# A change to a kernel

A Trainium2 kernel in raw Bass. Each change is traced through the code before it is run; then its result is given, and at the end why.

## The inputs

From the reference program:

~~~python
D_MODEL = 1024
BATCH = 1
SEQ = 256
DEPTH = 2
MEM_LEN = 256
EPS = 1e-6
D_FF = 2816
CONV_WIDTH = 3
CONV_CH = D_MODEL // 2
SWA_HEADS = 8
SWA_KV_HEADS = 2
SWA_HEAD_DIM = 64
WINDOW = 128
MOBA_HEADS = 8
MOBA_KV_HEADS = 4
MOBA_HEAD_DIM = D_MODEL // MOBA_HEADS
MOBA_BLOCK = 256
MOBA_TOPK = 3
MOBA_Q_CHUNK = 16
REL_BUCKETS = 32
REL_MAX_DIST = 128
REL_HEADS = SWA_HEADS
XA_HEADS = 4
XA_HEAD_DIM = 128
XA_W = XA_HEADS * XA_HEAD_DIM
N_EVEN = (DEPTH + 1) // 2
N_ODD = DEPTH // 2
SWA_Q_W = SWA_HEADS * SWA_HEAD_DIM
SWA_KV_W = SWA_KV_HEADS * SWA_HEAD_DIM
EVEN_IN = 3 * CONV_CH + SWA_Q_W + 2 * SWA_KV_W
EVEN_MIX = CONV_CH + SWA_Q_W
MOBA_Q_W = MOBA_HEADS * MOBA_HEAD_DIM
MOBA_KV_W = MOBA_KV_HEADS * MOBA_HEAD_DIM
ODD_IN = MOBA_Q_W + 2 * MOBA_KV_W
DEPTH_2 = 1
CHUNK = 64
D_PLE = 256
D_CONV = 512
CONV_WIDTH_2 = 31
N_HEADS_GLA = 4
D_GLA_K = 256
D_GLA_V = 512
HEAD_K = D_GLA_K // N_HEADS_GLA
HEAD_V = D_GLA_V // N_HEADS_GLA
GATE_RANK = 16
GATE_TAU = 16.0
def setup_inputs(seed=0):
    out = dict(first_inputs(seed))
    for name, value in second_inputs(seed + 1).items():
        if name != "x":
            out[name + "_2"] = value
    return out
def setup_inputs(seed=0):
    import zlib
    import numpy as np
    out = dict(_drawn_inputs(seed))
    spreads = {}
    factors = {'ffn1_norm': 3.516,
     'ev_sinks': 4.247,
     'xa_norm': 8.0,
     'mem_norm': 8.0,
     'ffn2_norm': 5.214,
     'conv_b_2': 3.878,
     'conv_ln_g_2': 3.096,
     'conv_ln_b_2': 8.0,
     'gate_b_2': 3.905,
     'gla_norm_2': 3.432,
     'ffn2_norm_2': 3.567,
     'ple_norm_2': 7.155}
    for name, (base, spread) in spreads.items():
        noise = np.random.default_rng([zlib.crc32(name.encode()), seed]).standard_normal(out[name].shape)
        drawn = base * np.exp(spread * noise) if base else spread * noise
        out[name] = __import__('jax').numpy.asarray(drawn.astype(out[name].dtype))
    for name, factor in factors.items():
        out[name] = (out[name] * factor).astype(out[name].dtype)
    return out
~~~

## The kernel

This version passes the check below. Parts that the changes do not touch are left out, as marked.

~~~python
from contextlib import ExitStack
import numpy as np
import concourse.bass as bass
from concourse import mybir
P = 128
T = 256
NT = T // P
D = 1024
KD = D // P
FF = 2816
UC = 256
NJ = FF // UC
HALF = 1024
# ... lines 14 to 25 left out
SPL = 6
LEAD = SPL - 1
EPS = 1e-6
MASKED = -1e38
ROWS, COLS, PAIRED, RANK, WIDE = "rows", "cols", "paired", "rank", "wide"
# ... lines 31 to 38 stand in the diff
F32R = mybir.dt.float32r
U32 = mybir.dt.uint32
ALU = mybir.AluOpType
ACT = mybir.ActivationFunctionType
AX = mybir.AxisListType
VECTORS, COL_OF, _at = [], {}, 0
for _input, _name, _n in (("ffn1_norm", "ffn1", 16), ("mem_norm", "mem", 8), ("mix_norm", "mix", 16),
# ... lines 46 to 57 stand in the diff
    large = 16 + (np.log(nf / np.float32(16)) / np.float32(np.log(8.0)) * np.float32(16)).astype(np.int32)
    b = np.where(d < 16, d, np.minimum(large, 31))
    return [int(np.argmax(b == n)) for n in range(32)] + [256]
def rows_of_vector(ap):
    dims = "abc"[:len(ap.shape)]
    flat = ap.rearrange(f"{' '.join(dims)} -> ({' '.join(dims)})") if len(dims) > 1 else ap
    return flat.rearrange("(r c) -> r c", c=P)
class Counter:
    def __init__(self, eng, sems):
        self.eng, self.sems, self.seen = eng, sems, {n: 0 for n in sems}
    def next(self, name, n=1):
        self.seen[name] += n
        self.eng.wait_ge(self.sems[name], self.seen[name])
    def skip(self, name, n):
        self.seen[name] += n
def build(nc, a, out):
# ... lines 74 to 148 left out
    with ExitStack() as ctx:
        def sb(name, shape, dt=F32):
            return ctx.enter_context(nc.sbuf_tensor(name, shape, dt))
        raw = sb("raw", [P, RAW, 2 * HALF])
        w_hi = sb("w_hi", [P, SPL, HALF], F32R)
        w_lo = sb("w_lo", [P, SPL, HALF], F32R)
        x = sb("x", [P, NT, D])
        xT = sb("xT", [P, KD, 2, T], F32R)
        xT_hi, xT_lo = xT[:, :, 0, :], xT[:, :, 1, :]
        yT_hi = sb("yT_hi", [P, KD, T], F32R)
        yT_lo = sb("yT_lo", [P, KD, T], F32R)
        memT_hi = sb("memT_hi", [P, KD, T], F32R)
        memT_lo = sb("memT_lo", [P, KD, T], F32R)
        hid_hi = sb("hid_hi", [P, 4, T], F32R)
        hid_lo = sb("hid_lo", [P, 4, T], F32R)
# ... lines 164 to 170 stand in the diff
        diag = sb("diag", [P, NT, P])
        scale_row = sb("scale_row", [P, T])
        small = sb("small", [P, 256])
        rank_w = sb("rank_w", [P, T])
        rank_x = sb("rank_x", [P, T])
        table = sb("table", [8, 32])
        spread = sb("spread", [8, 384])
        bank = ctx.enter_context(nc.psum_tensor("bank", [P, 8, 512], F32))
        mean_sq, rstd = small[:, 0:2], small[:, 2:4]
        both_gains = small[:, 212:220]
# ... lines 181 to 201 left out
        q_sb = arena[:, 6144:8192].rearrange("p (h t) -> p h t", t=T)
        k_sb = arena[:, 8192:9216].rearrange("p (h t) -> p h t", t=T)
# ... lines 204 to 210 stand in the diff
        conv_v = arena[:, 9472:9988].rearrange("p (n c) -> p n c", n=2)
# ... lines 212 to 218 stand in the diff
        g_q, g_k = arena[:, 3200:3712], arena[:, 3712:4224]
        g_v = arena[:, 4224:5248].rearrange("p (t d) -> p t d", t=NT)
        g_r = arena[:, 5248:6272].rearrange("p (t d) -> p t d", t=NT)
        g_z, g_l, g_cum = arena[:, 6272:6784], arena[:, 6784:7296], arena[:, 7296:7808]
# ... lines 223 to 229 stand in the diff
        low_mask, up_mask = arena[:, 12032:12160], arena[:, 12160:12288]
        state = bias[:, 0:3, :]
        reset = bias[:, 3, :]
        gla_gain = bias[:, 4:6, :].rearrange("p a c -> p (a c)")
        sq_c = arena[:, 0:1024].rearrange("p (n c) -> p n c", n=4)
        o_nat = arena[:, 9344:10368].rearrange("p (t d) -> p t d", t=NT)
# ... lines 236 to 259 stand in the diff
        def d_bank(t, n):
            return bank[:, 4 + 2 * t + n, :]
        def y_bank(t, half):
            return t if half else 4 + t
        def swa_y_bank(t, half):
            return t if half else 4 + 2 * t
        def raw_half(v):
            kind = units[v // 2][0]
            slot = raw[:, (v // 2) % RAW, :]
            hi, lo = w_hi[:, v % SPL, :], w_lo[:, v % SPL, :]
# ... lines 270 to 284 left out
        def _(sp):
# ... lines 286 to 318 left out
            while u < len(units):
                if done < len(ffns) and u == ffns[done][0]:
# ... lines 321 to 327 left out
                    if u == 0:
                        sp.dma_start(mem_in[:, :, :], a["mem"][0].rearrange("(t p) d -> p t d", p=P))\
                            .then_inc(sem["mem_loaded"], 16)
                        sp.dma_start(sink, a["ev_sinks"].to_broadcast([P, 8])).then_inc(sem["sinks_loaded"], 16)
                        sp.dma_start(gain_row[:, :], a["final_norm"].rearrange("(a n) -> a n", a=1).to_broadcast([P, D]))\
                            .then_inc(sem["gain_loaded"], 16)
                        sp.wait_ge(sem["rank_zero"], 1)
# ... lines 335 to 351 left out
            sp.wait_ge(sem["act_result"], 1)
            sp.dma_start(out_rows[:, 0, :], result[:, 0, :]).then_inc(sem["out_stored"], 16)
            sp.wait_ge(sem["dve_result"], 1)
# ... lines 355 to 357 left out
        def _(pool):
            pool.memset(ident[:, :], 0.0).then_inc(sem["pool_const"], 1)
            pool.memset(spread[:, :], MASKED).then_inc(sem["pool_const"], 1)
            pool.memset(unit_sq[:, :], 1.0).then_inc(sem["pool_const"], 1)
            pool.wait_ge(sem["pool_const"], 3)
            pool.affine_select(out=ident[:, :], in_=ident[:, :], compare_op=ALU.not_equal, fill=1.0, base=0,
                               pattern=[[-1, P]], channel_multiplier=1).then_inc(sem["pool_const"], 1)
            pool.memset(rank_w[:, :], 0.0).then_inc(sem["rank_zero"], 1)
# ... lines 366 to 368 left out
            for b in range(32):
                lo, hi = 256 - starts[b + 1], 256 - starts[b]
                last = pool.tensor_copy(spread[:, lo:hi], table[:, b:b + 1].to_broadcast([8, hi - lo]))
# ... lines 372 to 380 stand in the diff
            pool.wait_ge(sem["spread_shifted"], 16)
            by_distance = shift_dram[:, :, P - 1:P - 1 + T]
            pool.dma_start(bias[:, :, :], by_distance).then_inc(sem["bias_loaded"], 16)
            pool.wait_ge(sem["bias_loaded"], 16)
            pool.affine_select(out=bias[:, :, :], in_=bias[:, :, :], compare_op=ALU.is_gt, fill=MASKED, base=0,
                               pattern=[[0, 8], [1, T]], channel_multiplier=-1).then_inc(sem["bias_masked"], 1)
            pool.wait_ge(sem["scale_ready"], 2)
            for n, m in enumerate((conv_c[:, 0, :], conv_u, conv_c[:, 1, :], conv_u, conv_b[:, 0, :], conv_b[:, 1, :])):
                pool.wait_ge(sem["nat_sb"], (1, 2, 4, 5, 6, 7)[n])
                m = m.rearrange("p (s t) -> p s t", s=2)
                pool.tensor_tensor(m, m, scale_row[:, None, :].to_broadcast([P, 2, T]), ALU.mult)\
                    .then_inc(sem["scaled"], 1)
            pool.wait_ge(sem["max_ready"], 6)
            pool.dma_start(bias[:, :, :], by_distance).then_inc(sem["bias_loaded"], 16)
            pool.wait_ge(sem["half_done"], 2 * ffns[3][0] + 16)
            made = 0
            def constant(ins):
                nonlocal made
                made += 1
                ins.then_inc(sem["gla_const"], 1)
                pool.wait_ge(sem["gla_const"], made)
# ... lines 402 to 410 left out
            g = CONV_GROUP
            constant(pool.tensor_tensor(one_of_group[:, :], ident[:, 0:g], ident[:, g:2 * g], ALU.add))
            for n in range(2, P // g):
                constant(pool.tensor_tensor(one_of_group[:, :], one_of_group[:, :], ident[:, n * g:(n + 1) * g], ALU.add))
# ... lines 415 to 425 stand in the diff
                m = glu[:, 2 * n:2 * n + 2, PAD:PAD + T]
                pool.tensor_tensor(m, m, scale_row[:, None, :].to_broadcast([P, 2, T]), ALU.mult)\
                    .then_inc(sem["scaled"], 1)
            pool.wait_ge(sem["first_guess"], 1)
            done = 0
            def step(ins):
                nonlocal done
                done += 1
                ins.then_inc(sem["pool_root"], 1)
                if done < POOL_ROOT_STEPS:
                    pool.wait_ge(sem["pool_root"], done)
# ... lines 437 to 449 left out
        def _(act):
            c = Counter(act, sem)
            v_next = [0]
            def split(i=None, v=None):
                v = v_next[0] if v is None else v
                if v >= n_half:
                    return
                slot = (v // 2) % RAW
                if v % 2 == 0:
                    need = landed[v // 2]
                    act.wait_ge(raw_ready[slot], need if i is None else need + 16 * LOOP_HALVES // 2 // RAW * i)
                if v >= SPL:
                    need = v - SPL + 1
                    act.wait_ge(sem["half_done"], need if i is None else need + LOOP_HALVES * i)
                src, hi, _ = raw_half(v)
                act.activation(hi, src, ACT.Copy).then_inc(sem["hi_ready"], 1)
                if i is None:
                    v_next[0] += 1
            def splits(n):
                for _ in range(n):
                    split()
# ... lines 471 to 498 left out
            def ffn_step(f, j, i=None, after_sums=None, after_hidden=None):
# ... lines 500 to 504 left out
                def gate_low():
                    act.wait_ge(sem["half_done"], plus(g_half + 2, LOOP_HALVES))
                    act.activation(gate_part[:, :, :], bank[:, 0:2, T:2 * T], ACT.Copy).then_inc(sem["gate_part_ready"], 1)
                def up_low():
                    act.wait_ge(sem["half_done"], plus(g_half + 4, LOOP_HALVES))
                    act.activation(up_part[:, :, :], bank[:, 2:4, T:2 * T], ACT.Copy).then_inc(sem["up_part_ready"], 1)
# ... lines 511 to 533 left out
                act.activation(hid_hi[:, 2 * jb:2 * jb + 2, :], hidden[:, jb, :].rearrange("p (s t) -> p s t", s=2),
                               ACT.Copy).then_inc(sem["hidden_hi_ready"], 1)
# ... lines 536 to 578 left out
            def evac(n, dst, b, func=ACT.Copy, src=None):
                act.wait_ge(sem["half_done"], n)
                src = bank[:, b, :] if src is None else src
                act.activation(dst, src, func).then_inc(sem["nat_sb"], 1)
            def evac_nat(n, dst, b, func=ACT.Copy):
# ... lines 584 to 586 left out
                last.then_inc(sem["nat_sb"], 1)
            def evac_rows(n, dst, b, scaled=True):
                for t in range(NT):
# ... lines 590 to 593 left out
                    act.activation(dst[:, t, :], bank[:, b + t, :], ACT.Copy, scale=rstd[:, t:t + 1] if scaled else 1.0)\
                        .then_inc(sem["nat_sb"], 1)
            def halves(m):
                return m.rearrange("p (s t) -> p s t", s=2)
            def evac_q(n, b):
                act.wait_ge(sem["half_done"], n)
                act.activation(q_sb[:, 2 * b:2 * b + 2, :], halves(bank[:, b, :]), ACT.Copy).then_inc(sem["q_ready"], 1)
# ... lines 601 to 621 left out
            def y_hi(n_banks, dst):
                for n in range(n_banks):
                    c.next("out_psum")
                    d, s = dst(n)
                    act.activation(d, s, ACT.Copy).then_inc(sem["y_hi_ready"], 1)
            for name, n, at in VECTORS[0:2]:
                act.dma_start(col_rows[at:at + n, 0, :], rows_of_vector(a[name])).then_inc(sem["first_gains_loaded"], 16)
            with nc.allow_non_contiguous_dma(reason="32 x 8 table"):
                act.dma_start(table[:, :], a["rel_bias"].rearrange("b h -> h b")).then_inc(sem["table_loaded"], 16)
            def first_split(v, ks, name):
                src, hi, _ = raw_half(v)
                act.activation(hi[:, ks, :], src[:, ks, :], ACT.Copy).then_inc(sem[name], 1)
# ... lines 634 to 671 left out
            last.then_inc(sem["nat_sb"], 1)
# ... lines 673 to 680 left out
            act.wait_ge(sem["conv_v_ready"], 1)
# ... lines 682 to 690 left out
            for n in range(2):
                act.wait_ge(sem["conv_ready"], n + 1)
                act.activation(yT_hi[:, 2 * n:2 * n + 2, :], halves(conv_y[:, n, :]), ACT.Copy).then_inc(sem["y_hi_ready"], 1)
# ... lines 694 to 743 left out
            def second_squares():
# ... lines 745 to 749 left out
                act.dma_start(gla_gain, a["gla_norm_2"].to_broadcast([P, 512])).then_inc(sem["gla_gain_loaded"], 16)
# ... lines 751 to 756 left out
            act.activation(g_l, g_l, ACT.Exp).then_inc(sem["act_step"], 1)
            c.next("act_step")
            act.activation(g_l, g_l, ACT.Ln, bias=1.0).then_inc(sem["act_step"], 1)
            c.next("act_step")
            splits(2)
            c.next("decays")
            act.activation(e_pos, g_cum, ACT.Exp, scale=1.0 / 16)
            act.activation(e_neg, g_cum, ACT.Exp, scale=-1.0 / 16).then_inc(sem["act_step"], 1)
            c.next("act_step")
            c.next("decays")
# ... lines 767 to 807 stand in the diff
            for pair in (slice(0, 2), slice(2, 4)):
                c.next("ln_ready")
                for n in range(pair.start, pair.stop):
                    g, b = COL_OF["ln_g_2"] + n, COL_OF["ln_b_2"] + n
                    last = act.activation(conv_acc[:, n, :], centred[:, n, :], ACT.Silu, scale=cols[:, g:g + 1],
                                          bias=cols[:, b:b + 1])
                last.then_inc(sem["act_step"], 1)
                c.next("act_step")
                act.activation(yT_hi[:, pair, :], conv_acc[:, pair, :], ACT.Copy).then_inc(sem["y_hi_ready"], 1)
# ... lines 817 to 822 left out
            def gate(t, c0, c1):
                act.activation(ple_gate[:, t, c0:c1], bank[:, 2 * t + c0 // 512, c0 % 512:c0 % 512 + c1 - c0], ACT.Sigmoid,
                               scale=rstd[:, t:t + 1]).then_inc(sem["gate_ready"], 1)
            def square(t, c0, c1, part):
                act.wait_ge(sem["gate_added"], part + 1)
                act.activation(squares[:, t, c0:c1], x[:, t, c0:c1], ACT.Square, scale=1.0 / 32,
                               accum_out=final_sq[:, part:part + 1]).then_inc(sem["final_sq_ready"], 1)
# ... lines 830 to 843 left out
            act.wait_ge(sem["with_gain"], 2)
            act.wait_ge(sem["pool_root"], POOL_ROOT_STEPS)
            act.activation(result[:, 0, :], result[:, 0, :], ACT.Copy, scale=final_rstd[:, 0:1])\
                .then_inc(sem["act_result"], 1)
            act.wait_ge(sem["final_rstd_ready"], 1)
            act.activation(result[:, 1, 0:512], result[:, 1, 0:512], ACT.Copy, scale=final_rstd[:, 1:2])\
                .then_inc(sem["act_result"], 1)
            act.wait_ge(sem["act_result"], 2)
            act.dma_start(out_rows[:, 1, 0:512], result[:, 1, 0:512]).then_inc(sem["out_stored"], 16)
        @block.vector
        def _(dve):
            c = Counter(dve, sem)
            v_next = [0]
            def link(ins, name="dve_step"):
                ins.then_inc(sem[name], 1)
                c.next(name)
            def split(i=None, v=None):
                v = v_next[0] if v is None else v
                if v >= n_half:
                    return
                dve.wait_ge(sem["hi_ready"], v + 1 if i is None else v + 1 + LOOP_HALVES * i)
                src, hi, lo = raw_half(v)
                dve.tensor_tensor(lo, src, hi.bitcast(F32), ALU.subtract).then_inc(sem["lo_ready"], 1)
                if i is None:
                    v_next[0] += 1
            def splits(n):
                for _ in range(n):
                    split()
# ... lines 872 to 931 left out
            def scaled(n, dst, b):
                dve.wait_ge(sem["half_done"], n)
                dve.tensor_tensor(dst, halves(bank[:, b, :]), scale_row[:, None, :].to_broadcast([P, 2, T]), ALU.mult)\
                    .then_inc(sem["proj_sb"], 1)
# ... lines 936 to 945 left out
            def ffn_step(f, j, i=None, after_hidden=None, late=False):
# ... lines 947 to 953 left out
                def gate_sum():
                    dve.wait_ge(sem["gate_part_ready"], plus(f.j0 + j + 1, 2))
                    dve.tensor_tensor(gate, bank[:, 0:2, 0:T], gate_part[:, :, :], ALU.add).then_inc(sem["gate_summed"], 1)
                def up_sum():
                    dve.wait_ge(sem["up_part_ready"], plus(f.j0 + j + 1, 2))
                    dve.tensor_tensor(up, bank[:, 2:4, 0:T], up_part[:, :, :], ALU.add).then_inc(sem["up_summed"], 1)
# ... lines 960 to 1036 left out
            def halves(m):
                return m.rearrange("p (s t) -> p s t", s=2)
# ... lines 1039 to 1081 left out
            def y_lo(n_banks, dst):
                for n in range(n_banks):
                    c.next("y_hi_ready")
                    lo, src, hi = dst(n)
                    dve.tensor_tensor(lo, src, hi.bitcast(F32), ALU.subtract).then_inc(sem["y_lo_ready"], 1)
            def memory_rstd():
                c.next("mean_sq", 2)
                rsqrt(mem_rstd, mem_sq, small[:, 4:6], small[:, 6:8], done="mem_rstd_ready")
            def vector_columns():
# ... lines 1091 to 1097 stand in the diff
                dve.wait_ge(sem[hi_name], n)
                src, hi, lo = raw_half(v)
                dve.tensor_tensor(lo[:, ks, :], src[:, ks, :], hi[:, ks, :].bitcast(F32), ALU.subtract)\
                    .then_inc(sem[lo_name], 1)
            early, late = slice(0, 4), slice(4, KD)
            xT_los(COL_OF["ffn1"], xT_hi, xT_lo, ks=range(2))
            first_split(0, early, "first_hi_ready", 1, "first_lo_ready")
            xT_los(COL_OF["ffn1"], xT_hi, xT_lo, ks=range(2, 4))
# ... lines 1106 to 1128 left out
            def conv_product(n):
                dve.wait_ge(sem["scaled"], 2 * n + 2)
# ... lines 1131 to 1147 left out
            dve.wait_ge(sem["bias_masked"], 1)
# ... lines 1149 to 1170 left out
            for n in range(2):
                dve.wait_ge(sem["scaled"], 5 + n)
                dve.tensor_tensor(conv_y[:, n, :], conv_y[:, n, :], conv_b[:, n, :], ALU.mult)\
                    .then_inc(sem["conv_ready"], 1)
# ... lines 1175 to 1235 left out
            norm(COL_OF["ffn2"] + KD, scale=1.0, n_done=end)
# ... lines 1237 to 1240 left out
            norm(COL_OF["mix_2"], scale=0.5, n_done=end)
# ... lines 1242 to 1244 left out
            scale_copy(7)
            dve.wait_ge(sem["half_done"], v + 2)
# ... lines 1247 to 1252 stand in the diff
            for i in range(2):
                g = COL_OF["gate_b_2"] + i
                link(dve.tensor_scalar(g_z[:, i * T:(i + 1) * T], bank[:, 7, i * T:(i + 1) * T], cols[:, g:g + 1],
                                       None, ALU.add))
            link(dve.scalar_tensor_tensor(g_l, g_z, -1.0, g_z, ALU.mult, ALU.min), "decays")
            c.next("act_step", 2)
            link(dve.scalar_tensor_tensor(g_z, g_z, 0.0, g_l, ALU.min, ALU.subtract))
            dve.tensor_tensor_scan(g_cum[:, 0:T], reset, g_z[:, 0:T], 0.0, ALU.mult, ALU.add)
            link(dve.tensor_tensor_scan(g_cum[:, T:2 * T], reset, g_z[:, T:2 * T], 0.0, ALU.mult, ALU.add), "decays")
# ... lines 1262 to 1267 left out
            scaled(v + 6, halves(g_k), 3)
            dve.wait_ge(sem["proj_sb"], P1 + 3)
            c.next("act_step")
            dve.scalar_tensor_tensor(q_dec, g_q, 0.125, e_pos, ALU.mult, ALU.mult)
# ... lines 1272 to 1274 left out
            dve.tensor_tensor(k_pos, g_k, e_pos, ALU.mult).then_inc(sem["gla_operands"], 1)
            scaled(v + 10, sig_b[:, 0:2, :], 2)
# ... lines 1277 to 1294 stand in the diff
                    dst = score[:, h, :].rearrange("p (n t) -> p n t", n=4)
# ... lines 1296 to 1314 stand in the diff
                s = slice(i * P, (i + 1) * P)
                link(dve.scalar_tensor_tensor(state[:, 1, s], state[:, 0, s], decay[:, 4 * i + 1:4 * i + 2],
                                              bank[:, 7, s], ALU.mult, ALU.add))
            for i in range(2):
                s = slice(i * P, (i + 1) * P)
                last = dve.scalar_tensor_tensor(state[:, 2, s], state[:, 1, s], decay[:, 4 * i + 2:4 * i + 3],
                                                bank[:, 6, T + i * P:T + (i + 1) * P], ALU.mult, ALU.add)
# ... lines 1322 to 1324 left out
            def gate_gain(n):
                dve.wait_ge(sem["nat_sb"], NAT_BEFORE_2 + 7 + n)
                part = slice(n * T, (n + 1) * T)
# ... lines 1328 to 1345 stand in the diff
                rs = o_rstd[:, 4 * h:4 * h + 4].rearrange("p (t i) -> p t i", t=2)[:, :, :, None]
                link(dve.tensor_tensor(by_head[:, h], src, rs.to_broadcast([P, 2, 2, P]), ALU.mult))
            gate_gain(1)
# ... lines 1349 to 1355 stand in the diff
            c.next("mean_psum")
            dve.tensor_tensor(centred[:, :, :], conv_acc[:, :, :], bank[:, 1, None, 0:T].to_broadcast([P, 4, T]),
                              ALU.subtract).then_inc(sem["var_in"], 1)
            split()
            c.next("var_psum")
            square, y, u = k_end[:, 0:T], k_end[:, T:2 * T], e_end[:, T:2 * T]
            link(dve.tensor_scalar(square, bank[:, 2, 0:T], EPS, None, ALU.add))
            link(dve.tensor_scalar(u.bitcast(U32), square.bitcast(U32), 1, None, ALU.logical_shift_right))
            link(dve.tensor_scalar(y.bitcast(U32), u.bitcast(U32), -1.0, float(0x5F3759DF), ALU.mult, ALU.add))
# ... lines 1365 to 1388 left out
            def gated(t, c0, c1, part):
                gate = ple_gate[:, t, c0:c1]
                dve.wait_ge(sem["gate_ready"], part + 1)
                link(dve.tensor_tensor(gate, gate, d_bank(t, c0 // 512)[:, c0 % 512:c0 % 512 + c1 - c0], ALU.mult))
                dve.tensor_tensor(x[:, t, c0:c1], x[:, t, c0:c1], gate, ALU.add).then_inc(sem["gate_added"], 1)
            def with_gain(t, c0, c1, part):
                dve.wait_ge(sem["gate_added"], part + 1)
                dve.scalar_tensor_tensor(result[:, t, c0:c1], x[:, t, c0:c1], -ROOT_SCALE, gain_row[:, c0:c1],
                                         ALU.mult, ALU.mult)\
                    .then_inc(sem["with_gain"], 1)
            def root(base, last):
# ... lines 1400 to 1407 left out
                dve.wait_ge(sem["with_gain"], 5)
# ... lines 1409 to 1416 left out
            dve.wait_ge(sem["final_sq_ready"], 2)
            link(dve.scalar_tensor_tensor(square, final_sq[:, 0:1], EPS, final_sq[:, 1:2], ALU.add, ALU.add))
            link(dve.tensor_scalar(u.bitcast(U32), square.bitcast(U32), 1, None, ALU.logical_shift_right))
            dve.tensor_scalar(y.bitcast(U32), u.bitcast(U32), -1.0, float(0x5F3759DF), ALU.mult, ALU.add)\
                .then_inc(sem["first_guess"], 1)
# ... lines 1422 to 1427 left out
            dve.wait_ge(sem["final_sq_ready"], 4)
            link(dve.scalar_tensor_tensor(base, final_sq[:, 2:3], EPS, final_sq[:, 3:4], ALU.add, ALU.add))
            dve.wait_ge(sem["final_sq_ready"], 5)
            root(base, final_sq[:, 4:5])
            dve.tensor_scalar(result[:, 1, 512:D], result[:, 1, 512:D], final_rstd[:, 1:2], None, ALU.mult)\
                .then_inc(sem["dve_result"], 1)
        @block.tensor
        def _(pe):
# ... lines 1436 to 1475 left out
            def wide_product(v, b, k):
                hi, lo = w_cols(v, k)
# ... lines 1478 to 1652 left out
            def transpose_probs(groups):
                for g, (t, heads, nk) in enumerate(groups):
# ... lines 1655 to 1657 left out
                    for blk in range(4):
                        last = pe.transpose(bank[:, PROBT_BANK[g], blk * P:(blk + 1) * P],
                                            prob[:, g, blk * P:(blk + 1) * P], ident[:, :])
                    last.then_inc(sem["probT_psum"], 1)
            def values(groups, v_of, out_of, last_of):
                for g, (t, heads, nk) in enumerate(groups):
                    c.next("probT_odd" if g % 2 else "probT_even")
                    for n, h in enumerate(heads):
# ... lines 1666 to 1668 left out
                                             start=kb == 0, stop=kb == nk // P - 1)
                        if (t, h) in last_of:
# ... lines 1671 to 1683 stand in the diff
                pe.wait_ge(sem["up_summed"], 6 + part)
                for k in range(4 * part, 4 * part + 4):
                    for t in range(NT):
                        at = (k % 2) * T + t * P
                        last = pe.transpose(bank[:, 2 + k % 4 // 2, at:at + P], mem_in[:, t, k * P:(k + 1) * P], ident[:, :])
                    if k % 2:
                        last.then_inc(sem["xT_psum"], 1)
            def transpose_p():
# ... lines 1692 to 1696 left out
                last.then_inc(sem["out_psum"], 1)
# ... lines 1698 to 1700 left out
            pe.wait_ge(sem["pool_const"], 4)
# ... lines 1702 to 1838 left out
            for banks, (k, q) in zip(SCORE_BANKS, ((k_neg, q_dec), (k_pos, q_neg))):
                c.next("gla_operands")
                for tt in range(NT):
                    for i in range(2):
                        at = (2 * tt + i) * P
# ... lines 1844 to 1846 left out
                last.then_inc(sem["gla_scores"], 1)
            c.next("gla_operands")
            c.next("nat_sb", 3)
            for tt in range(NT):
                for i in range(2):
                    last = pe.transpose(bank[:, 4, (2 * tt + i) * P:(2 * tt + i + 1) * P],
                                        k_end[:, i * T + tt * P:i * T + (tt + 1) * P], ident[:, :])
            last.then_inc(sem["k_nat_psum"], 1)
            c.next("proj_sb", 2)
            wide_rows(1, X)
            c.next("proj_sb")
# ... lines 1858 to 1879 stand in the diff
            for ch in (0, 2, 1):
                tt, r = ch // 2, ch % 2
                for h in range(2):
                    for i in range(2):
                        head = 2 * i + h
                        at = (2 * tt + i) * P if r == 0 else i * P
                        last = pe.matmul(bank[64 * h:64 * h + 64, 6 + r, at:at + P],
# ... lines 1887 to 1893 stand in the diff
                    at = (2 * tt + i) * P
                    for h in range(2):
                        head = 2 * i + h
                        pe.matmul(bank[:, OUT_BANKS[h], at:at + P], score[:, h, at:at + P],
                                  g_v[:, tt, head * P:(head + 1) * P], start=at == 0, stop=False, skip_group_check=True)
            for tt, chunks in ((1, (2, 3)), (0, (1,))):
                for i in range(2):
                    at = (2 * tt + i) * P
                    for ch in chunks:
                        r = ch % 2
                        for h in range(2):
                            last = pe.matmul(bank[64 * r:64 * r + 64, OUT_BANKS[h], at:at + P],
                                             q_dec[64 * h:64 * h + 64, i * T + ch * 64:i * T + ch * 64 + 64],
# ... lines 1907 to 1918 stand in the diff
                for tt in range(NT):
                    at = (head % 2) * T + tt * P
                    last = pe.transpose(bank[:, OUT_BANKS[head // 2], at:at + P], o_nat[:, tt, head * P:(head + 1) * P],
# ... lines 1922 to 1934 stand in the diff
            for n in range(4):
                last = pe.matmul(bank[:, 2, 0:T], ones, sq_c[:, n, :], start=n == 0, stop=n == 3)
            last.then_inc(sem["var_psum"], 1)
            for tile in (5, 6, 7):
                row_half(take(), d_bank, Y, tile, False, False)
            c.next("y_lo_ready")
            for tile in (0, 1):
                row_half(take(), d_bank, Y, tile, False, False)
            c.next("y_lo_ready")
# ... lines 1944 to 1988 left out
~~~

## The check

Each version is built for the chip and then run in the instruction-level simulator with its race detector on. The run must end, and the outputs must be finite and agree with the reference within bounds. A version can fail by a data race, a semaphore race, a deadlock, NaN or inf, wrong values, a read of memory that it has not written, or a refusal by the build. The simulator fills memory that was never written with NaN and refuses most reads of bytes that still belong to an earlier tile.

## Change 1, to the kernel above

~~~diff
--- before.py
+++ after.py
@@ -31,8 +31,11 @@
 GATE_RANK = 16
 CONV_TAPS = 31
 CONV_GROUP = 32
-CONV_BANKS = (0, 1, 2, 3)
-FOLD_BANK = (None, 5, 5, 0)
+CONV_STRIPS = P // CONV_GROUP
+CONV_STEPS = 8
+CONV_BANK = (0, 1, 2, 3)
+GLU_WIDTH = 288
+STRIP = 256 + CONV_STEPS - 1
 SCORE_BANKS = ((6, 7), (0, 3))
 OUT_BANKS = (6, 7)
 F32 = mybir.dt.float32
@@ -46,12 +49,13 @@
                           ("xa_norm", "xa", 16), ("ffn2_norm", "ffn2", 16), ("ffn1_norm_2", "ffn1_2", 8),
                           ("mix_norm_2", "mix_2", 8), ("ffn2_norm_2", "ffn2_2", 8), ("ple_norm_2", "ple_2", 8),
                           ("ev_conv_w", "conv_w", 12), ("conv_b_2", "conv_b_2", 4), ("conv_ln_g_2", "ln_g_2", 4),
-                          ("conv_ln_b_2", "ln_b_2", 4), ("conv_w_2", "conv_w_2", 124), ("gate_b_2", "gate_b_2", 2)):
+                          ("conv_ln_b_2", "ln_b_2", 4), ("conv_w_2", "conv_w_2", 128), ("gate_b_2", "gate_b_2", 2)):
     VECTORS.append((_input, _n, _at))
     COL_OF[_name] = _at
     _at += _n
 N_COLS = _at
 FIRST_COLS = 24
+GAIN_AT = 264
 def bucket_starts():
     d = np.arange(256)
     nf = np.maximum(d, 1).astype(np.float32)
@@ -164,7 +168,7 @@
         arena = sb("arena", [P, 12288])
         bias = sb("bias", [P, 8, T])
         gain_row = sb("gain_row", [P, D])
-        cols = sb("cols", [P, 256])
+        cols = sb("cols", [P, 260])
         ident = sb("ident", [P, P])
         unit_sq = sb("unit_sq", [P, P])
         one_of_group = sb("one_of_group", [P, CONV_GROUP])
@@ -204,7 +208,7 @@
         v_sb = arena[:, 9216:10240].rearrange("p (t d) -> p t d", t=NT)
         mem_k = arena[:, 10240:11264].rearrange("p (h t) -> p h t", t=T)
         mem_v = arena[:, 11264:12288].rearrange("p (t d) -> p t d", t=NT)
-        col_rows = arena[:, 2176:2432].rearrange("p (a c) -> p a c", a=2)
+        col_rows = arena[:, 2176:2560].rearrange("p (a c) -> p a c", a=3)
         swa_k, swa_v = k_sb[:, 0, :], arena[:, 9216:9472].rearrange("p (t d) -> p t d", t=NT)
         conv_c = arena[:, 7168:8192].rearrange("p (n c) -> p n c", n=2)
         conv_u = arena[:, 8448:8960]
@@ -212,7 +216,7 @@
         conv_b = arena[:, 10240:11264].rearrange("p (n c) -> p n c", n=2)
         conv_y = arena[:, 11264:12288].rearrange("p (n c) -> p n c", n=2)
         PAD = CONV_TAPS - 1
-        glu = arena[:, 0:4 * (T + PAD)].rearrange("p (n c) -> p n c", n=4)
+        glu = arena[:, 0:4 * GLU_WIDTH].rearrange("p (n c) -> p n c", n=4)
         conv_acc = arena[:, 1152:2176].rearrange("p (n c) -> p n c", n=4)
         sig_b = arena[:, 2176:3200].rearrange("p (n c) -> p n c", n=4)
         centred = arena[:, 2176:3200].rearrange("p (n c) -> p n c", n=4)
@@ -223,7 +227,7 @@
         e_pos, e_neg, e_end = arena[:, 7808:8320], arena[:, 8320:8832], arena[:, 8832:9344]
         q_dec, q_neg = g_z, g_l
         k_neg, k_pos, k_end = arena[:, 9344:9856], arena[:, 9856:10368], arena[:, 10368:10880]
-        k_nat = e_pos
+        k_nat = bias[:, 6:8, :].rearrange("p a c -> p (a c)")
         score = arena[:, 10880:11904].rearrange("p (h c) -> p h c", h=2)
         ones = arena[:, 11904:12032]
         ln_rstd = e_end[:, 0:T]
@@ -236,24 +240,25 @@
         p_in = arena[:, 6144:6656].rearrange("p (t c) -> p t c", t=NT)
         squares = arena[:, 7168:9216].rearrange("p (t d) -> p t d", t=NT)
         ple_gate = arena[:, 9216:11264].rearrange("p (t d) -> p t d", t=NT)
-        conv_part = arena[:, 2176:3200].rearrange("p (n c) -> p n c", n=4)
+        groups_of_pair = 2 * CONV_STRIPS
+        strips = [arena[:, at:at + groups_of_pair * STRIP].rearrange("p (g c) -> p g c", c=STRIP) for at in (7268, 2120)]
         def tap_weights(tile):
             m = (memT_lo if tile >= 2 else memT_hi)[:, :, :].rearrange("p k t -> p (k t)").bitcast(F32)
-            n = CONV_TAPS * CONV_GROUP
-            return m[:, (tile % 2) * n:(tile % 2 + 1) * n].rearrange("p (j c) -> p j c", c=CONV_GROUP)
+            return m[:, (tile % 2) * HALF:(tile % 2 + 1) * HALF].rearrange("p (j c) -> p j c", c=CONV_GROUP)
         spread_dram = nc.dram_tensor("spread_dram", [8, 384], F32).ap()
         shift_dram = nc.dram_tensor("shift_dram", [P, 8, 512], F32).ap()
+        glu_dram = nc.dram_tensor("glu_dram", [4 * P, GLU_WIDTH], F32).ap()
         names = """vectors_loaded first_gains_loaded first_gains_psum x_loaded x1_loaded first_part_loaded second_part_loaded first_hi_ready first_lo_ready mem_loaded table_loaded sinks_loaded gain_loaded rank_loaded
             p_loaded gla_gain_loaded spread_stored spread_shifted bias_loaded out_stored
-            pool_const spread_ready bias_masked gla_const rank_zero tap_diags
+            pool_const spread_ready bias_masked gla_const rank_zero rows_zero tap_diags
             vectors_psum cols_ready
             hi_ready lo_ready half_done
             residual mean_sq mem_rstd_ready mem_normed diag_ready scale_psum scale_ready scaled xT_psum xT_hi_ready xT_lo_ready acc_ready
             gate_part_ready up_part_ready gate_summed up_summed gate_scaled up_scaled act_gate_ready hidden_ready hidden_hi_ready hidden_lo_ready
             q_ready proj_sb nat_sb scores first_rows max_ready exp_ready probs_ready probT_psum probT_even probT_odd
-            out_psum y_hi_ready y_lo_ready conv_v_ready conv_ready conv_tap dve_step act_step
+            out_psum y_hi_ready y_lo_ready conv_v_ready conv_ready dve_step act_step
             rank_psum decays gla_operands gla_scores score_ready kv_psum states_ready ln_ready
-            k_nat_psum k_nat_ready glu_ready conv_psum conv_part_ready conv_folded conv_evac o_square gated mean_psum var_in var_psum gate_ready gate_added with_gain first_guess pool_root ple_rstd_ready final_sq_ready final_rstd_ready act_result dve_result""".split()
+            k_nat_psum k_nat_ready glu_ready glu_stored first_strips_loaded second_strips_loaded conv_psum conv_evac o_square gated mean_psum var_in var_psum gate_ready gate_added with_gain first_guess pool_root ple_rstd_ready final_sq_ready final_rstd_ready act_result dve_result""".split()
         sem = {n: ctx.enter_context(nc.semaphore(n)) for n in names}
         raw_ready = [ctx.enter_context(nc.semaphore(f"raw_ready{i}")) for i in range(RAW)]
         block = ctx.enter_context(nc.Block())
@@ -372,9 +377,17 @@
                 last.then_inc(sem["spread_ready"], 1)
             pool.wait_ge(sem["spread_ready"], 32)
             pool.dma_start(spread_dram, spread[:, :]).then_inc(sem["spread_stored"], 16)
+            pool.memset(col_rows[P - CONV_GROUP:P, 1, :], 0.0).then_inc(sem["rows_zero"], 1)
             for name, n, at in VECTORS[2:]:
-                pool.dma_start(col_rows[at % P:at % P + n, at // P, :], rows_of_vector(a[name]))\
-                    .then_inc(sem["vectors_loaded"], 16)
+                if name != "conv_w_2":
+                    pool.dma_start(col_rows[at % P:at % P + n, at // P, :], rows_of_vector(a[name]))\
+                        .then_inc(sem["vectors_loaded"], 16)
+            pool.wait_ge(sem["rows_zero"], 1)
+            for r in range(CONV_STRIPS):
+                taps = a["conv_w_2"][0, r * CONV_STEPS:min((r + 1) * CONV_STEPS, CONV_TAPS), :]
+                n = taps.shape[0] * (4 * P // CONV_GROUP)
+                pool.dma_start(col_rows[0:n, 1, r * CONV_GROUP:(r + 1) * CONV_GROUP],
+                               taps.rearrange("j (s c) -> (j s) c", c=CONV_GROUP)).then_inc(sem["vectors_loaded"], 16)
             pool.wait_ge(sem["spread_stored"], 16)
             pool.dma_start(bass.AP(shift_dram.tensor, 0, [[8 * 512 + 1, P], [512, 8], [1, 384]]),
                            bass.AP(spread_dram.tensor, 0, [[0, P], [384, 8], [1, 384]])).then_inc(sem["spread_shifted"], 16)
@@ -415,11 +428,12 @@
             w = COL_OF["conv_w_2"]
             for half, m in enumerate((memT_hi, memT_lo)):
                 m = m[:, :, :].rearrange("p k t -> p (k t)").bitcast(F32)
-                for tile in range(1 - half, 2):
-                    with pool.Fori(0, CONV_TAPS) as j:
-                        tap = cols[:, bass.ds(4 * j + (w + 2 * half + tile), 1)]
-                        pool.tensor_tensor(m[:, bass.ds(j * g + tile * CONV_TAPS * g, g)], one_of_group[:, :],
-                                           tap.to_broadcast([P, g]), ALU.mult).then_inc(sem["tap_diags"], 1)
+                for tile in range(2):
+                    with pool.Fori(0, CONV_STEPS) as j:
+                        for n in range(CONV_STRIPS):
+                            tap = cols[:, bass.ds(16 * j + (w + 4 * (2 * half + tile) + n), 1)]
+                            pool.tensor_tensor(m[:, bass.ds(j * (4 * g) + (tile * HALF + n * g), g)], one_of_group[:, :],
+                                               tap.to_broadcast([P, g]), ALU.mult).then_inc(sem["tap_diags"], 1)
             pool.wait_ge(sem["scale_ready"], 8)
             for n in range(2):
                 pool.wait_ge(sem["nat_sb"], NAT_BEFORE_2 + 1 + 2 * n)
@@ -767,41 +781,53 @@
             act.activation(e_end, e_end, ACT.Exp, scale=1.0 / 16)
             act.activation(decay, decay_in, ACT.Exp, scale=1.0 / 16).then_inc(sem["act_step"], 1)
             c.next("act_step")
+            def glu_store(pair):
+                act.wait_ge(sem["glu_ready"], pair + 1)
+                rows = glu_dram.rearrange("(n p) c -> p n c", p=P)
+                act.dma_start(rows[:, 2 * pair:2 * pair + 2, :], glu[:, 2 * pair:2 * pair + 2, :])\
+                    .then_inc(sem["glu_stored"], 16)
+            def strip_loads(pair, name):
+                act.wait_ge(sem["glu_stored"], 16 * (pair + 1))
+                for r in range(CONV_STRIPS):
+                    shifted = bass.AP(glu_dram.tensor, pair * 2 * P * GLU_WIDTH + r * CONV_STEPS,
+                                      [[GLU_WIDTH, CONV_GROUP], [CONV_GROUP * GLU_WIDTH, groups_of_pair], [1, STRIP]])
+                    act.dma_start(strips[pair][r * CONV_GROUP:(r + 1) * CONV_GROUP, :, :], shifted)\
+                        .then_inc(sem[name], 16)
             for n in range(2):
                 evac(v + 8 + 4 * n, glu[:, 2 * n:2 * n + 2, PAD:PAD + T], 1 + 3 * n, src=halves(bank[:, 1 + 3 * n, :]))
                 splits(2)
+                if n:
+                    glu_store(0)
                 act.wait_ge(sem["proj_sb"], PROJ_BEFORE_2 + 4 + n)
                 m = sig_b[:, 2 * n:2 * n + 2, :]
                 act.activation(m, m, ACT.Sigmoid).then_inc(sem["nat_sb"], 1)
                 splits(2)
-            def conv_parts():
+            def conv_evac(tile):
                 c.next("conv_psum")
-                act.activation(conv_part[:, 0:2, :], bank[:, CONV_BANKS[0]:CONV_BANKS[1] + 1, 0:T], ACT.Copy)\
-                    .then_inc(sem["conv_part_ready"], 1)
-            def conv_evac(tile):
-                c.next("conv_folded")
                 at = COL_OF["conv_b_2"] + tile
-                act.activation(conv_acc[:, tile, :], bank[:, FOLD_BANK[tile], 0:T], ACT.Identity,
+                act.activation(conv_acc[:, tile, :], bank[:, CONV_BANK[tile], 0:T], ACT.Identity,
                                bias=cols[:, at:at + 1]).then_inc(sem["conv_evac"], 1)
+            act.wait_ge(sem["gla_scores"], 2)
+            strip_loads(0, "first_strips_loaded")
+            glu_store(1)
             c.next("k_nat_psum")
             act.activation(k_nat, bank[:, 4, :], ACT.Copy).then_inc(sem["k_nat_ready"], 1)
-            splits(4)
+            splits(2)
+            strip_loads(1, "second_strips_loaded")
+            splits(2)
             evac_rows(v + 18, g_v, 1)
             evac_nat(v + 20, g_r[:, :, 0:T], 5, func=ACT.Silu)
             splits(2)
-            conv_parts()
+            conv_evac(0)
             c.next("out_psum")
             for h in range(2):
                 act.activation(score[:, h, :], bank[:, OUT_BANKS[h], :], ACT.Square).then_inc(sem["o_square"], 1)
             conv_evac(1)
-            conv_parts()
+            conv_evac(2)
             evac_nat(v + 22, g_r[:, :, T:2 * T], 4, func=ACT.Silu)
             splits(2)
-            conv_evac(2)
-            conv_parts()
-            y_hi(1, lambda n: (yT_hi[:, 4:6, :], halves(bank[:, OUT_BANKS[0], :])))
             conv_evac(3)
-            y_hi(1, lambda n: (yT_hi[:, 6:8, :], halves(bank[:, OUT_BANKS[1], :])))
+            y_hi(2, lambda n: (yT_hi[:, 4 + 2 * n:6 + 2 * n, :], halves(bank[:, OUT_BANKS[n], :])))
             c.next("var_in")
             act.activation(sq_c[:, :, :], centred[:, :, :], ACT.Square).then_inc(sem["var_in"], 1)
             splits(3)
@@ -1091,7 +1117,7 @@
                 c.next("vectors_psum")
                 link(dve.tensor_copy(cols[:, FIRST_COLS:N_COLS], bank[:, 0, FIRST_COLS:N_COLS]))
                 g = COL_OF["ffn1_2"]
-                link(dve.tensor_tensor(both_gains, cols[:, g:g + KD], bank[:, 0, T:T + KD], ALU.mult), "cols_ready")
+                link(dve.tensor_tensor(both_gains, cols[:, g:g + KD], bank[:, 0, GAIN_AT:GAIN_AT + KD], ALU.mult), "cols_ready")
             dve.wait_ge(sem["first_gains_psum"], 1)
             link(dve.tensor_copy(cols[:, 0:FIRST_COLS], bank[:, 7, T:T + FIRST_COLS]), "cols_ready")
             def first_split(v, ks, hi_name, n, lo_name):
@@ -1247,6 +1273,7 @@
             dve.tensor_tensor(rank_x[:, :], bank[:, 0, 0:T], scale_row[:, :], ALU.mult).then_inc(sem["proj_sb"], 1)
             scaled(v + 4, halves(g_q), 1)
             link(dve.memset(glu[:, :, 0:PAD], 0.0))
+            link(dve.memset(glu[:, :, PAD + T:GLU_WIDTH], 0.0))
             splits(2)
             dve.wait_ge(sem["gla_const"], N_GLA_CONST)
             c.next("rank_psum")
@@ -1277,18 +1304,16 @@
             c.next("act_step")
             dve.tensor_tensor(k_end, g_k, e_end, ALU.mult).then_inc(sem["gla_operands"], 1)
             splits(4)
-            scaled(v + 14, sig_b[:, 2:4, :], 5)
-            splits(2)
-            for n in range(2):
+            def glu_product(n):
                 dve.wait_ge(sem["nat_sb"], NAT_BEFORE_2 + 2 + 2 * n)
                 dve.wait_ge(sem["scaled"], 6 + n + 1)
                 s = slice(2 * n, 2 * n + 2)
                 link(dve.tensor_tensor(glu[:, s, PAD:PAD + T], glu[:, s, PAD:PAD + T], sig_b[:, s, :], ALU.mult),
                      "glu_ready")
-            def conv_parts():
-                c.next("conv_psum")
-                dve.tensor_copy(conv_part[:, 2:4, :], bank[:, CONV_BANKS[2]:CONV_BANKS[3] + 1, 0:T])\
-                    .then_inc(sem["conv_part_ready"], 1)
+            glu_product(0)
+            scaled(v + 14, sig_b[:, 2:4, :], 5)
+            splits(2)
+            glu_product(1)
             c.next("gla_scores", 2)
             for m, banks in zip((low_mask, up_mask), SCORE_BANKS):
                 for h in range(2):
@@ -1296,19 +1321,7 @@
                     mask = m.bitcast(U32)[:, None, :].to_broadcast([P, 4, P])
                     link(dve.copy_predicated(dst, mask, bank[:, banks[h], :].rearrange("p (n t) -> p n t", n=4)),
                          "score_ready")
-            w = COL_OF["conv_w_2"]
-            at = COL_OF["conv_b_2"]
-            dve.tensor_scalar(conv_acc[:, 0, :], glu[:, 0, 0:T], cols[:, w:w + 1], cols[:, at:at + 1], ALU.mult, ALU.add)\
-                .then_inc(sem["conv_tap"], 1)
-            def taps(lo, hi):
-                with dve.Fori(lo, hi) as j:
-                    dve.wait_ge(sem["conv_tap"], j)
-                    dve.scalar_tensor_tensor(conv_acc[:, 0, :], glu[:, 0, bass.ds(j, T)], cols[:, bass.ds(4 * j + w, 1)],
-                                             conv_acc[:, 0, :], ALU.mult, ALU.add).then_inc(sem["conv_tap"], 1)
-            splits(2)
-            taps(1, 9)
-            splits(2)
-            taps(9, 14)
+            splits(4)
             c.next("kv_psum")
             link(dve.tensor_copy(state[:, 0, :], bank[:, 6, 0:T]))
             for i in range(2):
@@ -1328,18 +1341,12 @@
                 link(dve.tensor_tensor(g_r[:, :, part], g_r[:, :, part],
                                        gla_gain[:, None, part].to_broadcast([P, NT, T]), ALU.mult))
             gate_gain(0)
-            taps(14, 17)
-            conv_parts()
-            taps(17, 24)
             c.next("o_square", 2)
             for h in range(2):
                 link(dve.tensor_reduce(o_ms[:, 4 * h:4 * h + 4], score[:, h, :].rearrange("p (n t) -> p n t", n=4),
                                        AX.X, ALU.add))
             link(dve.tensor_scalar(o_ms, o_ms, 1.0 / P, None, ALU.mult))
             rsqrt(o_rstd, o_ms, small[:, 200:208], small[:, 220:228])
-            conv_parts()
-            taps(24, CONV_TAPS)
-            c.skip("conv_tap", CONV_TAPS)
             by_head = o_nat.rearrange("p t (i h d) -> p h t i d", i=2, h=2)
             for h in range(2):
                 src = bank[:, OUT_BANKS[h], :].rearrange("p (t i d) -> p t i d", t=2, i=2)
@@ -1349,7 +1356,6 @@
             for n in range(2):
                 part = o_nat[:, :, n * T:(n + 1) * T]
                 dve.tensor_tensor(part, part, g_r[:, :, n * T:(n + 1) * T], ALU.mult).then_inc(sem["gated"], 1)
-            conv_parts()
             split()
             y_lo(2, lambda n: (yT_lo[:, 4 + 2 * n:6 + 2 * n, :], halves(bank[:, OUT_BANKS[n], :]),
                                yT_hi[:, 4 + 2 * n:6 + 2 * n, :]))
@@ -1671,13 +1677,15 @@
                             last.then_inc(sem["out_psum"], 1)
             def vectors():
                 pe.wait_ge(sem["gate_summed"], NJ)
-                pe.wait_ge(sem["vectors_loaded"], 16 * (len(VECTORS) - 2))
-                n = N_COLS - P
+                pe.wait_ge(sem["vectors_loaded"], 16 * (len(VECTORS) - 3 + CONV_STRIPS))
+                n = N_COLS - 2 * P
                 pe.wait_ge(sem["gain_loaded"], 16)
                 for k in range(KD):
-                    pe.transpose(bank[:, 0, T + k:T + k + 1], gain_row[0:1, k * P:(k + 1) * P], ident[0:1, 0:1])
+                    pe.transpose(bank[:, 0, GAIN_AT + k:GAIN_AT + k + 1], gain_row[0:1, k * P:(k + 1) * P], ident[0:1, 0:1])
                 pe.transpose(bank[:, 0, 0:P], col_rows[:, 0, :], ident[:, :])
-                pe.transpose(bank[:, 0, P:N_COLS], col_rows[0:n, 1, :], ident[0:n, 0:n]).then_inc(sem["vectors_psum"], 1)
+                pe.transpose(bank[:, 0, P:2 * P], col_rows[:, 1, :], ident[:, :])
+                pe.transpose(bank[:, 0, 2 * P:N_COLS], col_rows[0:n, 2, :], ident[0:n, 0:n])\
+                    .then_inc(sem["vectors_psum"], 1)
             def memory(part):
                 if part == 0:
                     c.next("mem_normed", 2)
@@ -1858,22 +1866,14 @@
             nat_unit(5, X)
             def conv_tile(tile):
                 weights = tap_weights(tile)
-                g = CONV_GROUP
-                for j in range(CONV_TAPS):
-                    out_at = slice(j % 4 * g, (j % 4 + 1) * g)
-                    for r in range(4):
-                        rows = slice(r * g, (r + 1) * g)
-                        last = pe.matmul(bank[out_at, CONV_BANKS[r], 0:T], weights[rows, j, :], glu[rows, tile, j:j + T],
-                                         start=j < 4, stop=j + 4 >= CONV_TAPS)
+                for j in range(CONV_STEPS):
+                    for n in range(CONV_STRIPS):
+                        last = pe.matmul(bank[n * CONV_GROUP:(n + 1) * CONV_GROUP, CONV_BANK[tile], 0:T],
+                                         weights[:, j * CONV_STRIPS + n, :],
+                                         strips[tile // 2][:, tile % 2 * CONV_STRIPS + n, j:j + T],
+                                         start=j == 0, stop=j == CONV_STEPS - 1)
                 last.then_inc(sem["conv_psum"], 1)
-            def conv_fold(tile):
-                c.next("conv_part_ready", 2)
-                for r in range(4):
-                    last = pe.matmul(bank[r * CONV_GROUP:(r + 1) * CONV_GROUP, FOLD_BANK[tile], 0:T], one_of_group[:, :],
-                                     conv_part[:, r, :], start=True, stop=True)
-                last.then_inc(sem["conv_folded"], 1)
-            pe.wait_ge(sem["glu_ready"], 2)
-            pe.wait_ge(sem["tap_diags"], 3 * CONV_TAPS)
+            pe.wait_ge(sem["tap_diags"], 4 * CONV_STEPS * CONV_STRIPS)
             c.next("score_ready", 4)
             c.next("nat_sb", 3)
             c.next("k_nat_ready")
@@ -1887,7 +1887,8 @@
                                          k_nat[64 * r:64 * r + 64, (2 * tt + i) * P + 64 * h:(2 * tt + i) * P + 64 * h + 64],
                                          g_v[64 * r:64 * r + 64, tt, head * P:(head + 1) * P], start=True, stop=True)
             last.then_inc(sem["kv_psum"], 1)
-            conv_tile(1)
+            pe.wait_ge(sem["first_strips_loaded"], 16 * CONV_STRIPS)
+            conv_tile(0)
             c.next("states_ready")
             for tt in range(NT):
                 for i in range(2):
@@ -1907,12 +1908,10 @@
                                              state[64 * h:64 * h + 64, ch - 1, i * P:(i + 1) * P],
                                              start=False, stop=True, skip_group_check=True)
             last.then_inc(sem["out_psum"], 1)
-            c.next("nat_sb")
-            conv_fold(1)
+            conv_tile(1)
+            pe.wait_ge(sem["second_strips_loaded"], 16 * CONV_STRIPS)
             conv_tile(2)
             nat_unit(4, X)
-            c.next("conv_evac")
-            conv_fold(2)
             conv_tile(3)
             c.next("gated", 2)
             for head in range(4):
@@ -1922,13 +1921,11 @@
                                         ident[:, :])
                 if head % 2:
                     last.then_inc(sem["out_psum"], 1)
-            conv_fold(3)
-            c.next("conv_evac", 2)
-            pe.wait_ge(sem["conv_tap"], CONV_TAPS)
+            c.next("conv_evac", 4)
             for n in range(4):
                 last = pe.matmul(bank[:, 1, 0:T], ones, conv_acc[:, n, :], start=n == 0, stop=n == 3)
             last.then_inc(sem["mean_psum"], 1)
-            c.next("nat_sb")
+            c.next("nat_sb", 2)
             c.next("y_lo_ready", 2)
             row_half(take(), d_bank, Y, 4, True, False)
             c.next("var_in", 2)
~~~

### Trace

1. The hunks in order.
   - Constants: `CONV_STRIPS` = 4, `CONV_STEPS` = 8, `GLU_WIDTH` = 288, `STRIP` = 263, one bank per conv tile.
   - `VECTORS`: `conv_w_2` has 128 rows; `GAIN_AT` = 264; `cols` is 260 wide; `col_rows` has three planes, arena 2176:2560.
   - `glu` is 0:1152; `k_nat` moves to `bias[:, 6:8]`; `strips` sit at 7268 and 2120; `tap_weights` is re-laid out; `glu_dram` is new.
   - Semaphores: `conv_tap`, `conv_part_ready` and `conv_folded` go; `rows_zero`, `glu_stored` and two strip semaphores arrive.
   - Pool: zeroed rows, four tap DMAs, new weight loops.
   - Act: `glu_store`, `strip_loads`, four `conv_evac` from banks 0 to 3.
   - DVE: gain column, a tail memset, `glu_product` split in two, all taps and `conv_parts` removed.
   - PE: three vector transposes, the new `conv_tile`, no folds, moved `nat_sb` and `conv_evac` waits.

2. Columns. Running sums: ffn1 0, mem 16, mix 24, xa 40, ffn2 56, ffn1_2 72, mix_2 80, ffn2_2 88, ple_2 96, conv_w 104, conv_b_2 116, ln_g 120, ln_b 124, conv_w_2 128, gate_b_2 256, so `N_COLS` = 258. `conv_w_2` fills plane 1 exactly and gate_b_2 takes plane 2 rows 0:2, which matches `n = N_COLS - 2 * P` = 2. Gain columns 264:272 clear 258. The users of arena 2432:2560 at that time are in omitted lines.

3. Vector count. 15 entries: `VECTORS[2:]` is 13, less one is 12, plus 4 tap DMAs is 16. PE waits for 16 × (15 − 3 + 4) = 256, equal.

4. Are unwritten `col_rows` bytes transposed? Strips r = 0..2 write 128 rows; r = 3 has 7 taps, 112 rows in columns 96:128. Rows 112:128 there come from the memset of rows 96:128, and `pool.wait_ge(sem["rows_zero"], 1)` precedes the overlapping DMAs. Plane 1 is complete.

5. Weight arithmetic. `cols[32r+c, w+16j+s]` = tap 8r+j of channel 32s+c. The Pool reads s = 4·tile+n and writes at j·128 + n·32, which PE reads as `j * CONV_STRIPS + n`. Strip partition 32r+c, group g, column x holds glu row 256·pair+32g+c, column 8r+x; with x = j+t that is tap 8r+j. Last: j = 7, t = 255, r = 3 gives column 286 with a zero weight. That column is zeroed by `dve.memset(glu[:, :, PAD + T:GLU_WIDTH], 0.0)`. `tap_diags` makes 4·8·4 = 128 increments, as awaited.

6. Banks. Tiles 0 and 3 use the score banks 0 and 3, which PE takes after `c.next("score_ready", 4)`. Tiles 1 and 2 use the g_v banks, whose evacuations precede `c.next("nat_sb", 3)`. The mean into bank 1 follows `c.next("conv_evac", 4)`. The `nat_sb` total on PE is kept: one plus one before, two at once now.

7. Could act stall? `glu_store(0)` needs `glu_product(0)`, which needs the first sigmoid and Pool's scaling, both fed by earlier act work. DVE then runs `scaled(v + 14...)`, which the second sigmoid needs. `gla_scores` 2 needs only earlier work, the DVE operands included. No cycle appears in the printed lines.

8. DMA order. `strip_loads(0)` waits for `glu_stored` 16, and `glu_store(1)` is issued only after that wait, so the two stores cannot fill each other's count. `strip_loads(1)` waits for 32.

9. Strips of pair 0: 8 × 263 = 2104 columns, 7268:9372. These cover the tail of q_neg (7268:7296), g_cum, e_pos, e_neg, e_end (8832:9344), and 28 columns 9344:9372 of k_neg. The q_neg and k_neg reads end before `gla_scores` 2. Does k_end's read of e_end? It lies before `glu_product(0)` on DVE, whose queue the Trainium skill calls strict FIFO, and act has waited for `glu_ready` 1 in `glu_store(0)`. The load is closed at its start. `k_nat` no longer sits there.

10. Strips of pair 1: 2120:4224. They cover sig_b, g_q, g_k and the last 56 columns of `conv_acc` tile 3. The sig_b and g reads precede `glu_ready` 2; `conv_evac(3)` writes that tail only after `conv_psum` 4, when tiles 2 and 3 have been read. Clean.

11. Who next writes 9344:9372? `o_nat = arena[:, 9344:10368]` also starts there. Its first 28 columns are t = 0, i = 0, h = 0, d = 0..27. Strip group 7 begins at 7268 + 7·263 = 9109, so the overlap is its columns x = 235..262. `conv_tile(1)` reads group 1·4+3 = 7 at n = 3: j = 0 reads x 0:256, j = 7 reads 7:263. Every step reads shared bytes.

12. Is the DVE write to `by_head[:, 0]` behind `conv_tile(1)`? PE's order is: output matmuls, `out_psum`, then `conv_tile(1)`, raising `conv_psum` to 2. Act: `conv_evac(0)` takes `conv_psum` 1, then `out_psum`, two Squares raising `o_square`, and only then `conv_evac(1)`. DVE: `gate_gain(0)` waits for `nat_sb` base+7, the first g_r evacuation, before `conv_evac(0)`; then `c.next("o_square", 2)`, two reduces, the rsqrt, and the `by_head` multiply. The removed `conv_parts()` calls held DVE's only waits on `conv_psum`. Between `o_square` and the multiply no printed line waits for anything later than `out_psum` on PE.

13. Might the chain be closed through another wait? The `link` calls concern only DVE, and `rsqrt` without a `done` name takes o_ms, an SBUF value. `gate_gain(1)` waits for g_r's second half, but comes after the writes. So the multiply and 8 matmuls of `conv_tile(1)` (n = 3, j = 0..7) touch the same bytes of all partitions with no order. `conv_tile(1)` is 32 fp32 matmuls of 256 columns, so they may still be running.

14. Ranking. The weights, columns, counts, DMA order and banks close in the printed lines. The open one is step 12: a PE read of strips[0] against a DVE write of `o_nat`, unordered on every schedule. Late reads would also yield wrong conv values, but a race detector would meet the missing order first. A data race is forecast.

Verdict before the run: it fails with a data race (chance of passing: 8 in 100).

### Result

The version failed with a data race.

~~~text
RaceCondition: Single-core race (core 0)
WRITE(arena) without proper synchronization with prior op READ(arena) which is PE instruction #7323, but this WRITE is only synchronized with PE instructions through #7319.
Prior Instruction I-11552 :  PE Matmult out=[dt.float32@bank_set+393728:[[4096, 32], [1, 256]]] in=[dt.float32@arena_set+9109:[[12288, 128], [1, 256]], dt.float32@memT_hi_set+1120:[[2048, 128], [1, 32]]] start_tensor_calc=True stop_tensor_calc=False tile_size=(128, 32) tile_position=(0, 96) 
Current Instruction I-5193 : DVE TensorTensor wait:S[dve_step]>=241 out=[dt.float32@arena_set+9344:[[12288, 128], [256, 4], [1, 128]]] in=[dt.float32@bank_set+3072:[[4096, 128], [1, 512]], dt.float32@small_set+192:[[256, 128], [1, 4], [0, 128]]] op=AluOpType.mult  update:S[dve_step]++1
~~~

## Trying a fix

Steps 11 to 13 hold. PE #7323 reads group 7 at 9109, with weights at 1120 and tile position 96: `conv_tile(1)`, j = 0, n = 3. DVE's `by_head` write at 9344 is ordered only through #7319. It must await `conv_psum` 2 first.

~~~diff
--- before.py
+++ after.py
@@ -1348,4 +1348,5 @@
             link(dve.tensor_scalar(o_ms, o_ms, 1.0 / P, None, ALU.mult))
             rsqrt(o_rstd, o_ms, small[:, 200:208], small[:, 220:228])
+            c.next("conv_psum", 2)
             by_head = o_nat.rearrange("p t (i h d) -> p h t i d", i=2, h=2)
             for h in range(2):
~~~

The second `conv_psum` increment sits on the last matmul of `conv_tile(1)`, so all its strip reads precede the first `o_nat` write. That tile needs nothing that DVE produces after the wait, and later increments come from PE in order, so neither a deadlock nor a semaphore race is expected. `centred` and `conv_evac(3)` are already behind the strip reads. The remaining risk is a fault in left-out lines or wrong values that the race hid. Chance of passing: 87 in 100.

The patched version passed the check.

The run confirms that waiting for `conv_psum` 2 closes the reported race and that no second fault lay behind it in the check; the patched version was not run on a chip. It cures the fault. Its cost is that the `by_head` multiplies, and the DVE work queued behind them, can no longer overlap `conv_tile(1)`. Starting pair 0 at 7240, so that it ends at 9344, is another place to mend, untested.

## Why change 1 failed

A wait orders a write only after the work that precedes the awaited increment. Act's Squares carry `out_psum` to DVE, and that increment comes before `conv_tile(1)` in the PE's order; matmuls complete in program order by the Trainium skill.

In the passing kernel no strips lay under `o_nat`, and the two `conv_parts()` calls before `by_head` waited on `conv_psum`.

Unsynchronized concurrent access to one memory is a real hazard by the skill: on a chip, early writes would feed attention output into the convolution. Not run.

The trace in hindsight. Steps 11 and 12 decided it: the 28 shared columns and a DVE chain that reaches the PE only through `out_psum`. Both hold when recounted. The result settles step 13's doubt: no left-out line ordered the write after the read. Step 2's users of arena 2432:2560 rested on left-out lines; the patched version, which keeps that placement, passed the check.

To carry over. When a change lays a new buffer over old scratch or removes waits, find every view that shares bytes with the buffer, down to its last columns, and check that the next writer of the shared bytes is ordered after their last reader, not merely after the result that the writer consumes.
